# A change to a kernel

A Trainium2 kernel in Tile. Each change is traced through the code before it is run; then its result is given, and at the end why.

## The inputs

From the reference program:

~~~python
D_MODEL = 1024
BATCH = 1
SEQ = 512
DEPTH = 2
CTX_LEN = 256
GRID_W = 64
N_EVEN = (DEPTH + 1) // 2
N_ODD = DEPTH // 2
EPS = 1e-6
D_FOURIER = D_MODEL // 2
N_FOURIER_GROUPS = 4
FOURIER_GROUP_DIM = D_FOURIER // N_FOURIER_GROUPS
D_HYENA = D_MODEL // 2
HYENA_EMB_DIM = 33
HYENA_BANDS = (HYENA_EMB_DIM - 1) // 2
HYENA_FILTER_WIDTH = 64
HYENA_TARGET = 1e-2
HYENA_FAST_DECAY_PCT = 0.3
HYENA_SLOW_DECAY_PCT = 1.5
HYENA_MIN_DECAY = math.log(HYENA_TARGET) / HYENA_FAST_DECAY_PCT
HYENA_MAX_DECAY = math.log(HYENA_TARGET) / HYENA_SLOW_DECAY_PCT
MLA_HEADS = 16
Q_LORA_RANK = 256
KV_LORA_RANK = 128
QK_NOPE_DIM = 64
QK_ROPE_DIM = 32
V_HEAD_DIM = 64
QK_HEAD_DIM = QK_NOPE_DIM + QK_ROPE_DIM
ROPE_THETA = 10000.0
Q_BLOCK = 128
D_FF = 2816
kernel_name = 'hybrid_fourier_hyena_mla_dit_block'
~~~

The reference program's inputs, by name, type and shape:

~~~text
x: float32 [1, 512, 1024]
c: float32 [1, 1024]
ctx: float32 [1, 256, 1024]
c_ctx: float32 [1024]
norm1: float32 [2, 1024]
norm2: float32 [2, 1024]
w_mod: float32 [2, 1024, 6144]
b_mod: float32 [2, 6144]
ffn_w_up: float32 [2, 1024, 5632]
ffn_conv_w: float32 [2, 3, 2816]
ffn_conv_b: float32 [2, 2816]
ffn_w_down: float32 [2, 2816, 1024]
fh_w_in: float32 [1, 1024, 2048]
fh_w_out: float32 [1, 1024, 1024]
hy_conv_w: float32 [1, 3, 1536]
hy_conv_b: float32 [1, 1536]
hy_filt_w1: float32 [1, 33, 64]
hy_filt_b1: float32 [1, 64]
hy_filt_w2: float32 [1, 64, 64]
hy_filt_b2: float32 [1, 64]
hy_filt_w3: float32 [1, 64, 64]
hy_filt_b3: float32 [1, 64]
hy_filt_w4: float32 [1, 64, 1024]
hy_freq: float32 [1, 64]
hy_bias: float32 [1, 512]
mla_w_in: float32 [1, 1024, 416]
mla_q_a_norm: float32 [1, 256]
mla_w_uq: float32 [1, 256, 1536]
mla_kv_a_norm: float32 [1, 128]
mla_w_ukv: float32 [1, 128, 2048]
mla_q_norm: float32 [1, 96]
mla_k_norm: float32 [1, 96]
mla_w_o: float32 [1, 1024, 1024]
~~~

## The kernel

This version passes the check below. Parts that the changes do not touch are left out, as marked.

~~~python
import math
from contextlib import ExitStack
import numpy as np
import concourse.bass as bass
import concourse.tile as tile
from concourse import mybir
F32 = mybir.dt.float32
F32R = mybir.dt.float32r
BF16 = mybir.dt.bfloat16
I32 = mybir.dt.int32
AF = mybir.ActivationFunctionType
ALU = mybir.AluOpType
AX = mybir.AxisListType
PSUM = bass.MemoryType.PSUM
P = 128
D = 1024
KD = 8
T = 512
# ... lines 19 to 22 left out
TV = 768
NF = 22
GROUPS0 = ((0, 4), (4, 7), (7, 10), (10, 13), (13, 16), (16, 22))
PLAIN0 = 5
GROUPS1 = ((0, 4), (4, 10), (10, 16), (16, 22))
EPS = 1e-6
MAGIC = 12582912.0
# ... lines 30 to 37 stand in the diff
EV03:1 EV02:1 AR1:0 UK:2 EV12:1 KH0:2 KH1:2 VP41:0 KSQ:2 KL1:2 SC11:1 KL0:2 VE31:0 SC05:1 EV05:1 SC13:1 KS:2 EX00:0 SC01:1 EV11:1 UK:3 EV01:1 SC04:1
SC14:1 SU10:0 SU11:0 WD:2 KSQ:3 KS:3 EX10:0 PW0:0 PW1:0 PW2:0 EX11:0 VE41:0 RT2:1 ZS0:0 ZS1:0 EV04:1 KH0:3 ZS2:0 EV13:1 U1:2 MA0:1 EV14:1 U0:2 SC15:1
TR1:2 KL0:3 MC0:1 EV15:1 U0:3 MB0:1 TR0:2 MA1:1 MB1:1 QC0:2 PW3:0 QC1:2 MC1:1 PW4:0 U1:3 MD0:1 AR0:1 PW5:0 QL0:2 ZT:0 SC00:2 QL1:2 KH1:3 EV00:2 MD1:1
AR1:1 VP21:0 ZM:0 SC10:2 VE21:0 SC12:2 KL1:3 ZR:0 EV10:2 EV12:2 ZB:0 SC03:2 SC02:2 SU00:1 SU10:1 EV03:2 SC01:2 EV02:2 EX00:1 VP51:0 TR0:3 VE51:0 WA:3
EV01:2 SC04:2 SU11:1 QT0:2 TR1:3 EV04:2 EX10:1 SC05:2 PW0:1 PW1:1 QC0:3 PW2:1 SU01:1 TB0:2 TX0:2 SQ0:2 QL0:3 EX11:1 WD:3 QT1:2 EV05:2 MA0:2 RD0:2
SC13:2 SC11:2 EX01:1 MC0:2 DV:0 OH:0 MB0:2 ZS0:1 ZS1:1 SQ1:2 ZS2:1 XA1:7 MD0:2 AR0:2 EV13:2 OL:0 TB1:2 TX1:2 RD1:2 SC14:2 ZT:1 EV11:2 SU00:2 EV14:2
SC15:2 QC1:3 EV15:2 UK:4 KH1:4 MA1:2 EX00:2 QL1:3 SC01:3 KSQ:4 MB1:2 SC00:3 KH0:4 PW3:1 PW4:1 MC1:2 MD1:2 PW5:1 ZM:1 EV00:3 SC02:3 EV01:3 KL0:4 ZR:1
EV02:3 KL1:4 SU01:2 SC03:3 SC10:3 AR1:2 SU10:2 SC12:3 EV10:3 EV12:3 EV03:3 ZB:1 SU11:2 EX01:2 KS:4 DV:1 UK:5 SC05:3 KSQ:5 SC04:3 EX10:2 KS:5 EV05:3
XD1:7 RT2:2 EV04:3 EX11:2 SC11:3 SC14:3 KH0:5 OH:1 SC13:3 ZS0:2 EV11:3 MA0:3 ZS1:2 ZS2:2 PW0:2 OL:1 PW1:2 MB0:3 PW2:2 SC15:3 U0:4 EV13:3 EV14:3 MC0:3
U1:4 ZT:2 MA1:3 TR0:4 MD0:3 QC0:4 TR1:4 ZM:2 QC1:4 MB1:3 KL0:5 AR0:3 QL0:4 PW3:2 PW4:2 PW5:2 EV15:3 U1:5 QL1:4 U0:5 SC10:4 ZR:2 MC1:3 SC00:4 KH1:5
EV10:4 EV00:4 SC12:4 EV12:4 SC02:4 EV02:4 SU01:3 SC11:4 EV11:4 SU00:3 SC03:4 MD1:3 EV03:4 EX00:3 ZB:2 SC05:4 KL1:5 SC01:4 SC04:4 AR1:3 DV:2 EV04:4
QT0:3 SU10:3 SU11:3 TR1:5 EV01:4 MA0:4 EX10:3 TR0:5 TB0:3 EV05:4 TX0:3 PW0:3 PW1:3 PW2:3 MC0:4 SC13:4 EX11:3 QC0:5 QL0:5 SQ0:3 OH:2 MB0:4 MD0:4 QT1:3
AR0:4 RD0:3 EX01:3 SC15:4 ZS0:3 ZS1:3 TB1:3 ZS2:3 TX1:3 EV13:4 SU01:4 SQ1:3 OL:2 SC14:4 EV15:4 RD1:3 ZT:3 UK:6 ZM:3 SC00:5 EV14:4 QC1:5 MA1:4 QL1:5
SC03:5 KSQ:6 PW3:3 PW4:3 MC1:4 EX01:4 PW5:3 EV03:5 SC10:5 KH1:6 MB1:4 EV00:5 KH0:6 XA0:7 SU00:4 ZR:3 MD1:4 EV10:5 SC12:5 KL1:6 KS:6 EX00:4 EV12:5
AR1:4 ZB:3 SC01:5 KL0:6 EV01:5 UK:7 SC04:5 KSQ:7 SU11:4 SU10:4 EV04:5 EX11:4 SC11:5 KS:7 SC02:5 SC05:5 DV:3 EX10:4 EV02:5 RT2:3 OH:3 ZS0:4 EV05:5
MA0:5 ZS1:4 EV11:5 U0:6 MC0:5 OL:3 MB0:5 MD0:5 AR0:5 ZS2:4 ZT:4 U1:6 SC14:5 TR0:6 QC0:6 SC13:5 PW0:4 QL0:6 KH0:7 PW1:4 PW2:4 EV13:5 PW3:4 EV14:5 U1:7
KL0:7 U0:7 SC00:6 SC15:5 MA1:5 EV15:5 SU00:5 ZM:4 TR1:6 PW4:4 MB1:5 EV00:6 MC1:5 MD1:5 QC1:6 ZR:4 PW5:4 SC03:6 AR1:5 SC01:6 QL1:6 EX00:5 EV03:6 EV01:6
ZB:4 SC10:6 EV10:6 DV:4 SC02:6 EV02:6 SC11:6 EV11:6 SC04:6 SC05:6 TR0:7 SU11:5 SU10:5 EV04:6 EV05:6 SC13:6 SU01:5 SC14:6 EX10:5 MA0:6 XD0:7 PW0:5
PW1:5 EX01:5 MC0:6 EX11:5 PW2:5 ZS0:5 ZS1:5 QC0:7 MB0:6 KH1:7 ZS2:5 EV13:6 MD0:6 AR0:6 EV14:6 SC12:6 OH:4 QL0:7 SC15:6 KL1:7 WO10:7 EV12:6 SC00:7
EV15:6 MA1:6 MB1:6 EV00:7 OL:4 SC01:7 MC1:6 TR1:7 EV01:7 QC1:7 MD1:6 AR1:6 SC03:7 SU00:6 SC04:7 PW3:5 EX00:6 ZT:5 PW4:5 QL1:7 PW5:5 EV03:7 EV04:7
SC02:7 SC05:7 SU01:6 SC10:7 EV05:7 EV10:7 MA0:7 SU10:6 MC0:7 WO11:7 EV02:7 SC11:7 SC12:7 SC14:7 WO12:7 ZM:5 EX10:6 MB0:7 MD0:7 EV11:7 WO00:7 EV12:7
ZR:5 ZB:5 DV:5 OH:5 AR0:7 EX01:6 SC15:7 SU11:6 SC13:7 SU00:7 EX11:6 PW0:6 PW1:6 PW2:6 ZS0:6 ZS1:6 ZS2:6 EV13:7 WO13:7 WO14:7 EV14:7 SU01:7 MA1:7 MB1:7
WO01:7 WO02:7 EV15:7 MC1:7 MD1:7 AR1:7 EX00:7 OL:5 ZT:6 WO03:7 WO04:7 ZM:6 SU10:7 EX01:7 ZR:6 EX10:7 SU11:7 EX11:7 WO15:7 PW3:6 ZB:6 PW4:6 PW5:6 PW0:7
PW1:7 PW2:7 DV:6 OH:6 ZS0:7 ZS1:7 ZS2:7 OL:6 ZT:7 PW3:7 ZM:7 PW4:7 ZR:7 PW5:7 WO05:7 WO06:7 WO16:7 ZB:7 DV:7 OH:7 OL:7 WO07:7 WO17:7
"""
OPENING = "QT1:0 RO:0"
SPLIT = (0,1)
def _columns():
    names = [("n1_0", 8), ("n1_1", 8), ("n2_0", 8), ("n2_1", 8), ("bm_0", 48), ("bm_1", 48)]
    names += [(f"fcw{i}{k}", NF) for i in range(2) for k in range(3)]
    names += [(f"fcb{i}", NF) for i in range(2)]
    names += [(f"hcw{k}", 12) for k in range(3)] + [("hcb", 12)]
    names += [("fb1", 1), ("fb2", 1), ("fb3", 1), ("ffr", 1)]
    names += [("qan", 2), ("kvan", 1), ("kpg", 1)]
    off, o = {}, 0
# ... lines 73 to 78 left out
R3 WH3 U1 D0 U2 Ra WL3 WHa Rb P30 WLa MM05 P31 D1 R5 PMb0 PMb5 MM42 PMa5 U0 PMa0 P32 P33 HI5 LO5 PMb4 D2 PMb2 SB PMa4
# ... lines 80 to 219 left out
class Builder:
    def __init__(self, ctx, tc, I, out, dbg=None):
        self.ctx, self.tc, self.nc, self.I, self.out = ctx, tc, tc.nc, I, out
# ... lines 223 to 227 left out
    def pool(self, name, bufs=1, space=None, side=None):
        st = ExitStack()
        kw = {}
        if space is not None:
            kw["space"] = space
        if side is not None:
            kw["side"] = side
        kw["reuse_waits"] = "tile"
        p = st.enter_context(self.tc.tile_pool(name=name, bufs=bufs, **kw))
        self.stacks = getattr(self, "stacks", {})
        self.stacks[name] = st
        return p
    def close(self, name):
        self.stacks.pop(name).close()
    def t(self, pool, shape, dt=F32, tag=None, bufs=None):
        kw = {"bufs": bufs} if bufs is not None else {}
        return pool.tile(shape, dt, tag=tag, name=self.nm(tag), **kw)
# ... lines 245 to 254 left out
    def col(self, name, j=0):
        o, _ = COLS[name]
        return self.pcol[:, o + j : o + j + 1]
# ... lines 258 to 260 left out
    def hi(self, dst, src, scale=None):
        if scale is None:
            self.nc.scalar.activation(dst, src, AF.Copy)
        else:
            self.nc.scalar.activation(dst, src, AF.Copy, scale=scale)
    def lo(self, dst, src, hi, eng=None):
        (eng or self.nc.vector).tensor_tensor(dst, src, hi.bitcast(F32), op=ALU.subtract)
    def wload(self, src, n=1024):
        return self.wsplit(self.wraw(src, n), n)
    def wraw(self, src, n=1024):
        raw = self.t(self.W, [P, 1024], F32, "wr")
        self.nc.sync.dma_start(raw[:, :n], src)
        return raw
    def wsplit(self, raw, n=1024):
        h = self.t(self.W, [P, 1024], F32R, "wh")
        l = self.t(self.W, [P, 1024], F32R, "wl")
        self.hi(h[:, :n], raw[:, :n])
        self.lo(l[:, :n], raw[:, :n], h[:, :n])
        return h, l
    def mm3(self, out, wh, wl, xh, xl, start, stop, more=False):
        mmul = self.nc.tensor.matmul
        kw = {"skip_group_check": True} if more else {}
        mmul(out, wh, xh, start=start, stop=False, **kw)
        mmul(out, wh, xl, start=False, stop=False, **kw)
        mmul(out, wl, xh, start=False, stop=stop, **kw)
# ... lines 286 to 301 left out
    def setup(self):
        nc, I = self.nc, self.I
        self.P0 = self.pool("P0")
        self.W = self.pool("W", bufs=3)
# ... lines 306 to 313 left out
        self.ones32 = self.t(p, [P, 32], F32, "ones32")
        nc.vector.memset(self.ones32, 1.0)
# ... lines 316 to 348 left out
    def gemv_dve(self, i, jt, conds=(0, 1), raw=None, row=None):
        nc = self.nc
        raw = self.wraw(self.I["wmodT"][i, jt]) if raw is None else raw
        for j in conds:
# ... lines 353 to 355 left out
            nc.vector.tensor_tensor(self.mod[i][:, jt, j : j + 1], acc, self.col(f"bm_{i}", jt), op=ALU.add)
# ... lines 357 to 361 left out
    def norm(self, i, k, x, hh, hl, c0, n, tp):
# ... lines 363 to 366 left out
        def stat(d, pos=None, apart=False):
            pos = d if pos is None else pos
            sq = tp()
            nc.scalar.activation(sq[:, :n], x[d][:, c0 : c0 + n], AF.Square)
            if pos == 0:
                box["sq"] = sq
            elif pos == KD - 1 and apart:
                fold()
                box["sq"] = sq
            else:
                nc.vector.tensor_tensor(box["sq"][:, :n], box["sq"][:, :n], sq[:, :n], op=ALU.add)
        def fold():
            rt = self.ms()
            for b in range(nj):
                nc.tensor.matmul(rt[:, b : b + 1], box["sq"][:, P * b : P * b + P], self.ones32[:, 0:1], start=True, stop=True)
# ... lines 382 to 393 left out
        def spread(keep):
# ... lines 395 to 397 left out
            if keep:
                o = (tp if keep is True else keep)()
# ... lines 400 to 402 left out
        def scaled(d):
            A, B = self.A[i][k][:, j, :], self.mod[i][:, 24 * k : 24 * k + 8, j]
            u = box[d] = tp()
            nc.vector.scalar_tensor_tensor(u[:, :n], x[d][:, c0 : c0 + n], A[:, d : d + 1], box["R"][:, :n], op0=ALU.mult, op1=ALU.mult)
            return nc.scalar.activation(hh[d][:, c0 : c0 + n], u[:, :n], AF.Identity, bias=B[:, d : d + 1])
        def low(d):
            B = self.mod[i][:, 24 * k : 24 * k + 8, j]
            return nc.vector.scalar_tensor_tensor(hl[d][:, c0 : c0 + n], box.pop(d)[:, :n], B[:, d : d + 1], hh[d][:, c0 : c0 + n].bitcast(F32),
                                                  op0=ALU.add, op1=ALU.subtract)
        def apply(d, step=None):
            if step != 1:
                ins = scaled(d)
            if step != 0:
                ins = low(d)
            return ins
        return stat, fin, apply
    def norm_hook(self, first, second):
        s1, f1, a1 = first
        s2, f2, a2 = second
        def hook(stage, j, m):
# ... lines 423 to 429 left out
            else:
# ... lines 431 to 433 left out
                if j >= 4:
                    take(KD - 1)
# ... lines 436 to 438 left out
        def take(n):
            while len(taken) < min(n, len(done)):
                s2(done[len(taken)], len(taken), True)
                taken.append(1)
        def rest():
            take(KD)
# ... lines 445 to 447 left out
        rest.steps = take, f2, a2
# ... lines 449 to 453 left out
    def conv3(self, dst, src, w0, w1, w2, b, segs):
# ... lines 455 to 457 left out
        for a, m in segs:
            lo, hi = slice(a, a + m - 1), slice(a + 1, a + m)
            nc.vector.scalar_tensor_tensor(dst[:, hi], src[:, lo], w0, dst[:, hi], op0=ALU.mult, op1=ALU.add)
            nc.vector.scalar_tensor_tensor(dst[:, lo], src[:, hi], w2, dst[:, lo], op0=ALU.mult, op1=ALU.add)
    def sine(self, ps, b):
# ... lines 463 to 466 left out
        v.tensor_scalar(a[:, :n], ps[:, :n], b, self.col("ffr"), op0=ALU.add, op1=ALU.mult)
# ... lines 468 to 477 left out
    def filter_mlp(self):
        nc, I = self.nc, self.I
# ... lines 480 to 485 left out
        def layer(l, h, step):
# ... lines 487 to 491 left out
            if step == 1:
                return self.sine(h, self.col(f"fb{l + 1}"))
# ... lines 494 to 507 left out
    def mixer(self):
        nc, I = self.nc, self.I
# ... lines 510 to 517 left out
        tp = lambda: self.t(self.S2, [P, 512], F32, "s2")
# ... lines 519 to 526 left out
        (s1, f1, a1), (s2, f2, a2) = self.norm(0, 0, x, hh, hl, 0, T, tp), self.norm(0, 0, x, hh, hl, C0, C, tp)
# ... lines 528 to 531 left out
        with self.tc.manual_schedule(engines={ENG.PE, ENG.DVE, ENG.SP, ENG.Activation}):
            layer = self.filter_mlp()
            warm = tp()[:, 0:256]
# ... lines 535 to 540 left out
            win = [self.wraw(I["w_in"][m]) for m in range(3)]
# ... lines 542 to 716 left out
        tiles = {"c": "45", "x": "0123"}
# ... lines 718 to 802 left out
        def turn(i, f):
            pt = self.mm()
# ... lines 805 to 889 left out
        def T3():
            pt, f = self.mm(), k_["f"]
# ... lines 892 to 901 left out
        def SP(s, ft):
            nt, kp, km = (1, 4, 5) if s == "c" else (2, 0, 2)
# ... lines 904 to 1070 left out
    def res_proj(self, i, sec, src_h, src_l, nk, wsrc, x, parts, hook=None, keep=None, pre=None, there=False, off=CX, k0=0, spare={}):
# ... lines 1072 to 1075 left out
        def load(m):
            if m in spare:
# ... lines 1078 to 1081 left out
                for c, n, _, _ in l.parts:
                    self.lo(l[:, c : c + n], raw[:, c : c + n], h[:, c : c + n])
# ... lines 1084 to 1086 left out
            if keep and len(parts) > 1 and m < len(keep):
                raw = self.wraw(wsrc(m), 128 * nk)
                h, l = (t_[:, : 128 * nk] for t_ in keep[m])
                self.hi(h, raw[:, : 128 * nk])
                self.lo(l, raw[:, : 128 * nk], h)
                return h, l
            return self.wload(wsrc(m), 128 * nk)
# ... lines 1094 to 1097 left out
        for stage, part in enumerate(parts):
            if stage:
                ahead.clear()
            for j, m in enumerate(second if stage else range(KD)):
# ... lines 1102 to 1107 left out
                wh, wl = ws.get(m, (None, None))
                ps = pre if first else self.mm()
                ks = [k0] + [k for k in range(nk) if k != k0]
                for k in () if first else ks:
                    w = slice(128 * k, 128 * k + 128)
                    for a, n in part[:1]:
                        self.mm3(ps[:, a : a + n], wh[:, w], wl[:, w], src_h[k][:, a : a + n], src_l[k][:, a : a + n], k == ks[0], k == ks[-1])
                for a, n in part[1:]:
                    for k in ks:
                        w = slice(128 * k, 128 * k + 128)
                        self.mm3(ps[:, a : a + n], wh[:, w], wl[:, w], src_h[k][:, a : a + n], src_l[k][:, a : a + n], k == ks[0], k == ks[-1])
                lo_c, hi_c = part[0][0], part[-1][0] + part[-1][1]
                for c, a, b, o in ((0, 0, T, 0), (1, CX, TV, off - CX)):
# ... lines 1121 to 1125 left out
    def layer0(self):
        nc, I = self.nc, self.I
# ... lines 1128 to 1131 left out
        tp = lambda: self.t(nt, [P, 512], F32, "nt")
        x = [self.t(self.xp, [P, TV], F32, f"xr{d}") for d in range(KD)]
        for d in range(KD):
            nc.sync.dma_start(x[d][:, 0:512], I["xT"][d])
            nc.sync.dma_start(x[d][:, CX:TV], I["cxT"][d])
        H = []
        for r in range(2):
            H.append([self.t(hp, [P, 4, TV], F32R, f"h{r}{s}") for s in "hl"])
        hh, hl = [[H[d // 4][s][:, d % 4, :] for d in range(KD)] for s in range(2)]
        nhook, rest = self.norm_hook(self.norm(0, 1, x, hh, hl, 0, T, tp), self.norm(0, 1, x, hh, hl, CX, C, tp))
# ... lines 1142 to 1154 left out
        for f, q in ((0, 0), (0, 1), (1, 0)):
            raw = self.wraw(I["w_up"][0, f, q])
            first[f, q] = raw, self.wsplit(raw)
        for n in ("yb", "yc", "ya", "yfit"):
            self.close(n)
        self.close("xp")
        return self.up0(x, H, hh, hl, rest.steps, first, gl + [(1, jt, (0, 1) if jt < 16 else (0,)) for jt in range(48)])
    def up0(self, x, H, hh, hl, steps, first, gl):
        nc, I = self.nc, self.I
# ... lines 1164 to 1167 left out
        xd = [self.t(d0, [P, TV], F32, f"xq{m}") for m in range(KD)]
        self.close("psA")
# ... lines 1170 to 1175 left out
        W2 = TV // 2
        cols = slice(0, W2), slice(W2, TV)
        half = slice(0, 512), slice(512, 1024)
        pair2 = slice(0, 2), slice(2, 4)
        fc = lambda name, f: self.col(f"fc{name}", f)
# ... lines 1181 to 1189 left out
        with self.tc.manual_schedule(engines={ENG.PE, ENG.DVE, ENG.Activation, ENG.SP, ENG.Pool}):
            take, f2, a2 = steps
            wt.update({key: t_[1] for key, t_ in first.items()})
            R["wr"] = Ring([first[key][0] for key in ((0, 0), (0, 1), (1, 0))])
            for i, s in enumerate(("wh", "wl")):
# ... lines 1195 to 1198 left out
            for q in range(2):
                for k in range(KD):
                    piece(ps[0, q, 0], 0, q, 0, [k])
                    if (q, k) == (0, 0):
                        take(KD)
# ... lines 1204 to 1216 left out
            def buffers():
                self.close("nt0")
                self.close("x0p")
                tp = self.pool("tsum")
                TT = {}
                for j in (1, 2, 4):
                    TT[j] = [self.t(tp, [P, 4, W2], F32R, f"T{j}{s}") for s in "hl"]
# ... lines 1224 to 1226 left out
                up["eg"], up["ev"], up["fg"] = [self.t(fx, [P, TV], F32, n) for n in ("eg", "ev", "fg")]
                R["wr"].free += self.ring(self.pool("raws"), [P, 1024], "wx", 2).free
# ... lines 1229 to 1234 left out
                R["st"] = self.ring(self.pool("st"), [P, TV], "st", 2)
                ax = self.pool("actx", side="right")
                for n in range(6):
                    self.t(ax, [P, 2 * TV], F32R, f"act{n}")
                self.t(ax, [P, 104], F32, "apad")
                R["act"] = Slots([lambda n=n: self.t(ax, [P, 2 * TV], F32R, f"act{n}") for n in range(6)])
# ... lines 1241 to 1247 left out
            def high(key, src, n=1024, rings=("wh", "wl")):
                wt[key] = [R[rings[0]].get(1), None]
                self.hi(wt[key][0][:, :n], src)
            def lower(key, src, n=1024, rings=("wh", "wl")):
                wt[key][1] = R[rings[1]].get(1)
                self.lo(wt[key][1][:, :n], src, wt[key][0][:, :n])
            def drop(key, rings=("wh", "wl")):
# ... lines 1255 to 1260 left out
            def HG(f):
                high((f, 0), raw[f, 0])
# ... lines 1263 to 1266 left out
            def HV(f):
                high((f, 1), raw[f, 1])
# ... lines 1269 to 1316 left out
            def TL(j, h):
                b = up["B"][-j]
                src = F(tt[j])[:, 2 * h * W2 : (2 * h + 2) * W2].rearrange("p (a b) -> p a b", b=W2)
                self.lo(b[1][:, pair2[h], b[2]], src, b[0][:, pair2[h], b[2]])
# ... lines 1321 to 1334 left out
            def HA(f):
                high((f, 2), raw[f, 1][:, half[1]], 512, ("bh", "bl"))
            def DA(f):
                lower((f, 2), raw[f, 1][:, half[1]], 512, ("bh", "bl"))
            def H1(f):
                high((f, 3), raw[f, 1])
# ... lines 1341 to 1343 left out
            def H4(f):
                high((f, 4), raw[f, 0])
# ... lines 1346 to 1401 left out
            def CC(f):
                taps(f, CX, TV)
# ... lines 1404 to 1413 left out
            def AH(f):
                acts[f] = R["act"].get(1)
                self.hi(acts[f][:, 0:TV], up["fg"])
            def AL(f):
                self.lo(acts[f][:, TV : 2 * TV], up["fg"], acts[f][:, 0:TV])
            width = lambda g: 128 * (GROUPS0[g][1] - GROUPS0[g][0])
            rings = lambda g: ("wh", "wl") if g == NL else ("bh", "bl")
            def LW(g, m):
                load(("d", g, m), I[f"w_dy{g}"][m], 1, width(g))
            def HW(g, m):
                high(("d", g, m), raw["d", g, m][:, : width(g)], width(g), rings(g))
# ... lines 1425 to 1427 left out
            def down(out, g, m, fs, c, n):
                a, b = GROUPS0[g]
                h, l = wt["d", g, m]
                for f in fs:
                    w, t_ = slice(128 * (f - a), 128 * (f - a) + 128), acts[f]
                    self.mm3(out, h[:, w], l[:, w], t_[:, c : c + n], t_[:, TV + c : TV + c + n], f == a, f == b - 1)
# ... lines 1434 to 1461 left out
            def XA(g, m):
# ... lines 1463 to 1467 left out
                nc.scalar.activation(s[:, CX:TV], p[1][:, CX - W2 : W2], AF.Identity, scale=gate(1))
# ... lines 1469 to 1486 left out
            for n in ("st", "wB", "raws", "fx", "tsum", "h0p"):
                self.close(n)
# ... lines 1489 to 1494 left out
            tp = lambda: self.t(nt, [P, 512], F32, "nt")
            x = [self.t(self.xp, [P, TV], F32, f"xr{d}") for d in range(KD)]
# ... lines 1497 to 1504 left out
            kp = self.pool("keep")
            kept = {m: [self.t(kp, [P, TV], F32R, f"k{m}{s}") for s in "hl"] for m in (7, 6, 5, 4, 3)}
            s1, f1, a1 = self.norm(1, 0, x, hh, hl, 0, 512, tp)
            s2, f2, a2 = self.norm(1, 0, x, hh, hl, CX, C, tp)
            done, taken = [], []
            def take(n):
                while len(taken) < min(n, len(done)):
                    s2(done[len(taken)], len(taken), True)
                    taken.append(1)
# ... lines 1514 to 1516 left out
            def split(m):
                h, l = wt["d", NL, m] = kept[m]
                r = raw["d", NL, m][:, :TV]
                self.hi(h, r)
                self.lo(l, r, h)
# ... lines 1522 to 1549 left out
                    get(m + 4)
                if m < 3:
                    for h in range(2):
                        add(m, ps["d", NL, m][h], 256 * h, 256 * h + 256, 0)
                else:
                    add(m, p, 0, 512, 0)
            self.make_A(1, 1, (0,))
# ... lines 1557 to 1565 stand in the diff
                down(p[:, 0:C], NL, j, range(a, a + 2), CX, C)
                if mid:
                    mid()
                down(p[:, 0:C], NL, j, range(a + 2, b), CX, C)
                slot[j] = wt["d", NL, j]
                return p
            def ctx(j, p):
                add(j, p, CX, TV, 1)
                done.append(j)
            p = row(0)
# ... lines 1576 to 1602 stand in the diff
        return x, hh, hl, (take, f2, a2), aw
    def attention(self, x, hh, hl, steps, aw):
        nc, I = self.nc, self.I
        v = nc.vector
        ENG = mybir.EngineType
        sg = ((0, 512), (512, 256))
# ... lines 1609 to 1612 left out
        kv, qa_ = self.t(pa, [P, 2 * TV], F32R, "kvh"), self.t(pa, [P, 2 * T], F32R, "qah")
        self.latent = kv[:, 0:1024], qa_
        kvh, kvl = kv[:, 0:TV], kv[:, TV : 2 * TV]
# ... lines 1616 to 1618 left out
        K = [[[self.t(pa, [P, TV], F32R if split(a, r) else F32, f"K{a}{r}{q}") for q in range(2 if split(a, r) else 1)] for r in range(2)] for a in range(2)]
# ... lines 1620 to 1624 left out
        pt = self.pool("pt", bufs=2, side="right")
        tp = lambda: self.t(pt, [P, 512], F32, "pt", 5)
        wp = self.wraw(I["w_pe"], 512)
        nc.sync.dma_start(msk, I["amsk"])
        rk = self.t(pt, [64, TV], F32, "ropeK", 1)
        nc.sync.dma_start(rk, I["ropeK"])
        nc.sync.dma_start(tabm, I["ropeM"])
        nc.sync.dma_start(tabx, I["ropeX"])
        gg = [self.t(pt, [P, 128], F32, "gg", 2) for _ in range(2)]
# ... lines 1634 to 1637 left out
        take, f2, a2 = steps
        def squares(srcs, n):
            sq = [tp() for _ in srcs]
            for s, src in zip(sq, srcs):
                nc.scalar.activation(s[:, :n], src, AF.Square)
            return sq, n
        def turn(groups, nfeat):
            rt = self.ms()
            j = 0
            for sq, n in groups:
                for b in range(n // P):
                    for i, s in enumerate(sq):
                        nc.tensor.matmul(rt[:, j : j + 1], s[:, P * b : P * b + P], self.ones32[:, 0:1], start=i == 0, stop=i == len(sq) - 1)
# ... lines 1651 to 1656 left out
        def spread(r, j0, n):
# ... lines 1658 to 1660 left out
            o = tp()
            nc.scalar.copy(o[:, :n], R[:, :n])
            return o
        def scaled(src, n, gain, R):
            u = tp()
            v.scalar_tensor_tensor(u[:, :n], src, gain, R[:, :n], op0=ALU.mult, op1=ALU.mult)
            return u
        with self.tc.manual_schedule(engines={ENG.PE, ENG.DVE, ENG.Activation, ENG.Pool}):
            pqa, pkv, ppe = [self.mm() for _ in range(3)]
            def qa(k, ms=(0, 1)):
                for m in ms:
                    wh, wl = aw[f"qa{m}"]
                    w = slice(128 * k, 128 * k + 128)
                    self.mm3(pqa[:, 512 * m : 512 * m + 512], wh[:, w], wl[:, w], hh[k][:, 0:T], hl[k][:, 0:T], k == 0, k == KD - 1)
# ... lines 1675 to 1679 left out
            take(KD)
            qa(5, (0,))
            f2(tp, 0)
            wph, wpl = self.t(pt, [P, 512], F32R, "whpe", 1), self.t(pt, [P, 512], F32R, "wlpe", 1)
            self.hi(wph, wp[:, :512])
            self.lo(wpl, wp[:, :512], wph)
# ... lines 1686 to 1691 left out
            f2(tp, 1)
            kv = aw["kv"]
            kx = lambda k: down(pkv, kv[0], kv[1], P, k, 0, T)
            kc = lambda k: down(pkv, kv[0], kv[1], P, k, 512, 256)
            px = lambda k: down(ppe, wph, wpl, 64, k, 0, T)
            pc = lambda k: down(ppe, wph, wpl, 64, k, 512, 256)
# ... lines 1698 to 1719 left out
            u = [scaled(pqa[:, 512 * m : 512 * m + 512], T, self.col("qan", m), Rq) for m in range(2)]
            for m in range(2):
                self.hi(qah[m], u[m])
            for m in range(2):
                self.lo(qal[m], u[m], qah[m])
            wq = {0: self.wload(I["w_uq"][0][:, :768], 768)}
            ck.append(squares([pkv[:, CX : CX + C]], C))
            px(6)
            px(7)
            rkv = turn(ck, P)
            for k in range(KD):
# ... lines 1731 to 1753 stand in the diff
                pass
            pairs, two = [Pair() for _ in range(KD)], [Pair() for _ in range(KD // 2)]
            for p, c in enumerate(pairs):
                c.s, c.i = two[p // 2], p % 2
                c.qT, c.ps, c.S, c.m, c.vp = {}, {}, {}, {}, {}
            for c in two:
                c.q = {}
            wo = {}
            def QT(c, s, g):
                ps = c.q[g] = K2.get(3)
                wh, wl = wq[s]
                for t_ in range(2):
                    for k in range(2):
                        r, w = slice(256 * g + 128 * t_, 256 * g + 128 * t_ + 128), slice(384 * k, 384 * k + 384)
                        self.mm3(ps[:, 512 * t_ : 512 * t_ + 384], qah[k][:, r], qal[k][:, r], wh[:, w], wl[:, w], k == 0, k == 1)
            QT(two[0], 0, 0)
            self.close("psA")
# ... lines 1771 to 1777 left out
            def RO(c, p):
                for j, c in enumerate(tok):
                    nc.tensor.matmul(rt[:, j : j + 1], sq[:, c : c + 128], self.ones32[0:32, 0:1], start=True, stop=True)
                for ps, (a, m) in zip(prot, sg):
                    nc.tensor.matmul(ps[:, :m], rot, kp[:, a : a + m], start=True, stop=True)
            def RS(c, p):
# ... lines 1784 to 1788 left out
            def RX(c, p, a):
                rows = slice(64, 128)
                for r in range(2):
# ... lines 1792 to 1794 left out
                    else:
                        for ps, (o, m) in zip(prot, sg):
                            self.hi(K[a][r][0][rows, o : o + m], ps[rows, :m])
                            if split(a, r):
                                self.lo(K[a][r][1][rows, o : o + m], ps[rows, :m], K[a][r][0][rows, o : o + m])
                for ps in prot:
                    S1.put(ps)
            pq = self.pool("pq")
            hold = self.t(self.W, [P, 1024], F32R, "wr")
            self.scr = self.t(pq, [P, 32], F32, "padq")[:, 0:1]
            def heads(c, g):
                return c.q[g].rearrange("p (t f) -> p t f", t=2)[:, :, 0:384]
            def SQ(c, s, g):
                c.qs = self.t(pq, [P, TV], F32, "sq", 1)
                nc.scalar.activation(c.qs.rearrange("p (t f) -> p t f", t=2), heads(c, g), AF.Square)
                K2.put(c.q[g])
            def TB(c, s, g):
                if g == 0:
                    c.t = self.t(pq, [P, 4, 4, 128], F32, "t2")
                v.tensor_tensor(c.t[:, 2 * g : 2 * g + 2, :, 0:96], heads(c, g).rearrange("p t (a f) -> p t a f", a=4),
                                tabm[:, 2 * g : 2 * g + 2, :].rearrange("p t (o f) -> p t o f", o=1).to_broadcast([P, 2, 4, 96]), op=ALU.mult)
                K2.put(c.q[g])
            def TX(c, s, g):
                v.tensor_tensor(c.t[:, 2 * g : 2 * g + 2, :, 96:128], heads(c, g).rearrange("p t (a f) -> p t a f", a=4)[:, :, :, 64:96],
                                tabx[:, 2 * g : 2 * g + 2, :].rearrange("p t (o f) -> p t o f", o=1).to_broadcast([P, 2, 4, 32]), op=ALU.mult)
                K2.put(c.q[g])
            def RD(c, s, g):
                if g == 0:
                    c.d = self.t(self.sm, [P, 24], F32, "rd_s")
                v.tensor_reduce(c.d[:, 8 * g : 8 * g + 8], c.qs.rearrange("p (a f) -> p a f", a=8), AX.X, ALU.add)
            def UK(c, p):
                c.k = K2.get(5 if split(1, c.i) else 4)
                w = slice(128 * p, 128 * p + 128)
                for a, m in sg:
                    self.mm3(c.k[:, a : a + m], wuk[0][:, w], wuk[1][:, w], kvh[:, a : a + m], kvl[:, a : a + m], True, True)
            def KSQ(c, p):
                c.ks = self.t(pq, [P, TV], F32, "sq", 1)
                nc.scalar.activation(c.ks, c.k[:, :TV], AF.Square)
                K2.put(c.k)
            def KH(c, p, a):
                self.hi(K[a][p % 2][0][0:64, :], c.k[64 * a : 64 * a + 64, :TV])
                K2.put(c.k)
            def KL(c, p, a):
                k = K[a][p % 2]
                self.lo(k[1][0:64, :], c.k[64 * a : 64 * a + 64, :TV], k[0][0:64, :])
                K2.put(c.k)
            def KS(c, p):
# ... lines 1842 to 1846 left out
            def RT(c, s, m):
                a, b = ((0, 28), (28, 40), (0, 40))[m]
                x = self.t(pq, [P, 40], F32, "nrt_s", 2)
                if a == 0:
                    v.tensor_scalar(x[:, 0:16], c.d[:, 0:16], 1.0 / 96, EPS, op0=ALU.mult, op1=ALU.add)
                    c.r = self.t(pq, [P, 40], F32, "rks", 2)
# ... lines 1853 to 1855 left out
                self.rsqrt(pq, x[:, a:b], b - a, c.r[:, a:b], 40)
# ... lines 1857 to 1864 left out
            def QC(c, p, a):
                q = self.t(pq, [P, T], F32R if split(a, c.i) else F32, "q1") if a else hold[:, 512:1024]
# ... lines 1867 to 1869 left out
            def QL(c, p, a):
                q = hold[:, 0:512] if a else self.t(pq, [P, T], F32R, "ql0")
                self.lo(q, c.ps[a], c.qT[a][0])
# ... lines 1873 to 1887 left out
            def MA(c, p, a):
                m = c.m[a] = self.t(pq, [P, 2, T], F32, f"mx{a}")
# ... lines 1890 to 1901 left out
            def EX(c, p, a, h):
                nc.scalar.activation(c.S[a, h], c.S[a, h], AF.Exp)
            def XT(c, p):
                nc.scalar.activation(self.scr, self.ones32[:, 0:1], AF.Exp)
            def VP(c, p, j, q):
                ps = c.vp[j, q] = (S1 if q and j < 3 else PV).get(1)
                w = slice(512 * q, 512 * q + 512)
                self.mm3(ps, kvh[:, tok[j] : tok[j] + 128], kvl[:, tok[j] : tok[j] + 128], wv[0][:, w], wv[1][:, w], True, True)
# ... lines 1910 to 1923 left out
            def ZS(c, p, i):
                if i == 0:
                    c.zz = PV.get(1)
                for a in range(2):
                    for h in range(2):
                        o = 64 * a + 32 * h
                        nc.tensor.matmul(c.zz[o : o + 32, :], self.ones32, c.S[a, h][:, i, :], start=i == 0, stop=i == 2, tile_position=(0, o))
                        SS.put(c.S[a, h])
            def ZT(c, p):
                c.z = self.t(self.W, [P, 1024], F32, "wr")
# ... lines 1934 to 1936 left out
            def ZR(c, p):
                c.zr = self.t(pq, [P, 16], F32, "zr")
# ... lines 1939 to 1948 left out
            def OL(c, p):
                self.lo(Ol[p], c.O, Oh[p])
            def WA(c, s):
                raw = self.wraw(I["w_uq"][s][:, :768], 768)
                h, l = self.t(self.W, [P, 1024], F32R, "wh"), self.t(self.W, [P, 1024], F32R, "wl")
# ... lines 1954 to 1956 left out
            def WD(c, s):
                h, l = wq[s]
                self.lo(l[:, :768], c.raw[:, :768], h[:, :768])
            def XA(c, p, m):
                raw = self.wraw(I["w_o"][m])
                h, l = self.t(self.W, [P, 1024], F32R, "wh"), self.t(self.W, [P, 1024], F32R, "wl")
                self.hi(h, raw)
                wo[m] = h, l, raw
            def XD(c, p, m):
                h, l, raw = wo[m]
                self.lo(l, raw, h)
# ... lines 1968 to 1973 left out
            ops = dict(QT=QT, SQ=SQ, TB=TB, TX=TX, RD=RD, UK=UK, KSQ=KSQ, KH=KH, KL=KL, KS=KS, RT=RT, U=U, TR=TR, QC=QC, QL=QL, SC=SC, EV=EV,
                       MA=MA, MB=MB, MC=MC, MD=MD, AR=AR, SU=SU, EX=EX, VP=VP, VE=VE, PW=PW, ZS=ZS, ZT=ZT, ZM=ZM, ZR=ZR, ZB=ZB, DV=DV, OH=OH, OL=OL,
                       WA=WA, WD=WD, XA=XA, XD=XD, WO=WO, RO=RO, RS=RS, RX=RX, XT=XT)
            by_two = ("QT", "SQ", "TB", "TX", "RD", "RT", "WA", "WD")
            def run(order):
                for token in order.split():
                    name, p = token.split(":")
                    f, p = name.rstrip("0123456789"), int(p)
                    args = [int(n) for n in name[len(f):]]
                    ops[f]((two if f in by_two else pairs)[p], p, *args)
            run(OPENING)
            self.dbg("lat", kvh, kvl, qah, qal)
            self.close("pt")
            self.gap("gap", 320, side="right")
            pO = self.pool("pO", side="right")
            Ol = [self.t(pO, [P, T], F32R, f"Ol{p}") for p in range(KD)]
            Oh = [self.t(pO, [P, T], F32R, f"Oh{p}") for p in range(KD)]
            Sp = self.pool("Sp")
            SS = self.ring(Sp, [P, 3, T], "S", 7)
            run(ORDER)
        self.dbg("V", V)
        self.dbg("O", Oh, Ol)
        self.close("Sp")
        self.close("pq")
        self.close("pV")
        return Oh, Ol, xd, wo["ps"]
    def layer1(self, x, hh, hl, steps, aw):
        nc, I = self.nc, self.I
        v = nc.vector
        ENG = mybir.EngineType
        oh, ol, xd, pre = self.attention(x, hh, hl, steps, aw)
# ... lines 2005 to 2010 left out
        tp = lambda: self.t(nt, [P, 512], F32, "nt")
# ... lines 2012 to 2016 left out
        def load(name):
            raw[name] = self.wraw(I["w_o"][name] if isinstance(name, int) else I["w_up"][1, name[0], name[1]])
        def split(name):
            if name in (2, 3, 7, (1, 0), (1, 1)):
                wt[name] = self.wsplit(raw.pop(name))
            elif name == (0, 1):
                h, l = wt[name] = self.latent
                r = raw.pop(name)
                self.hi(h, r)
                self.lo(l, r, h)
            else:
# ... lines 2028 to 2030 left out
                self.lo(l, r, h)
# ... lines 2032 to 2034 left out
        with self.tc.manual_schedule(engines={ENG.PE, ENG.DVE, ENG.Activation, ENG.SP}):
# ... lines 2036 to 2044 left out
            self.close("psB")
            self.ps = self.pool("psA", space=PSUM)
            self.ms()
            (s1, f1, a1), (s2, f2, a2) = [self.norm(1, 1, x, hh, hl, c, 256, tp) for c in (0, 256)]
# ... lines 2049 to 2067 left out
            for m in range(2, KD):
                ps = row(m, 0)
                name, raws, rows = ahead[m]
                split(name)
                for r in raws:
# ... lines 2073 to 2144 left out
        self.close("psA")
    def up1(self, x, B, there):
        nc, I = self.nc, self.I
        v = nc.vector
        for n in ("pO", "gap", "pa", "wo", "wgap", "nt"):
            self.close(n)
        tp = self.pool("tsum")
        TT = {j: [self.t(tp, [P, 1024], F32R, f"T{j}{s}") for s in "hl"] for j in (1, 2, 3, 4)}
# ... lines 2153 to 2161 left out
        fc = lambda name, f: self.col(f"fc{name}", f)
        def pair(key, src, n=1024):
            h = wt[key] = [self.t(self.W, [P, 1024], F32R, "wh"), None]
            self.hi(h[0][:, :n], src[:, :n])
        def rest(key, src, n=1024):
            h = wt[key]
            h[1] = self.t(self.W, [P, 1024], F32R, "wl")
            self.lo(h[1][:, :n], src[:, :n], h[0][:, :n])
# ... lines 2170 to 2173 left out
        def LG(f):
            raw[f, 0] = self.wraw(I["w_up"][1, f, 0])
        def LV(f):
            raw[f, 1] = self.wraw(I["w_up"][1, f, 1])
# ... lines 2178 to 2225 left out
        def TL(j, h):
            self.lo(TT[j][1][:, half[h]], tt[j][:, half[h]], TT[j][0][:, half[h]])
# ... lines 2228 to 2240 left out
        def DA(f):
            self.lo(wt[f, 2][1], raw[f, 1][:, half[1]], wt[f, 2][0])
# ... lines 2243 to 2308 left out
        def AL(f):
            self.lo(acts[f][:, 512:1024], fg[f], acts[f][:, 0:512])
        width = lambda g: 128 * (GROUPS1[g][1] - GROUPS1[g][0])
        def LW(g, m):
            raw["d", g, m] = self.wraw(I[f"w_dx{g}"][m], width(g))
# ... lines 2314 to 2347 left out
        for n in ("a2", "agap", "actx", "fx", "tsum"):
            self.close(n)
    def build(self):
# ... lines 2351 to 2353 left out
        for n in ("xres", "h2p", "fit", "dx", "d0", "dr", "sm", "W", "P0"):
            self.close(n)
# ... lines 2356 to 2361 left out
def constants():
# ... lines 2363 to 2431 left out
    rk = np.zeros((64, TV))
    rk[:, :T] = np.concatenate([co, si])
    rk[:32, CX:TV] = 1.0
    c["ropeK"] = rk
# ... lines 2436 to 2525 left out
    I = {k: nc.dram_tensor(k, a.shape, mybir.dt.from_np(a.dtype), kind="ExternalInput").ap() for k, a in arrs.items()}
# ... lines 2527 to 2533 left out
~~~

## The check

Each version is built for the chip and then run in the instruction-level simulator with its race detector on. The run must end, and the outputs must be finite and agree with the reference within bounds. A version can fail by a data race, a semaphore race, a deadlock, NaN or inf, wrong values, a read of memory that it has not written, or a refusal by the build. The simulator fills memory that was never written with NaN and refuses most reads of bytes that still belong to an earlier tile. Tile gives a tile its slot at its first write; tiles of one tag take their slots in the order in which the code first writes them, while other ready work may be reordered; a deadlock over slots is found when the kernel is built. The race detector takes semaphore waits and drains, with what follows from them, as order. Queue order serves between TensorE's matmuls and transposes, except in the row-tile case below; on another engine it does not order a compute instruction's write after an earlier compute instruction's read, whatever the distance. It also counts as data races, when nothing orders them, two engines on one PSUM bank and 32-partition quadrant, reads included; two matmuls from different row tiles of one tiling mode into one bank and quadrant; and two Pool instructions in which different Q7 cores both read or both write the same 16 partitions, the cores being counted from each operand's start partition. A wait on an engine's compute instruction covers its earlier compute instructions. Most reads of SBUF or PSUM bytes last written under another tensor's name are refused, padding included.

## Change 1, to the kernel above

~~~diff
--- before.py
+++ after.py
@@ -30,8 +30,9 @@
 TWO_PI = 2.0 * math.pi
 PI_LO = float(np.nextafter(np.float32(math.pi), np.float32(0)))
 ORDER = """
-SQ0:0 TB0:0 TX0:0 SQ1:0 TB1:0 TX1:0 VP10:0 VP30:0 VE10:0 RD0:0 VE30:0 UK:0 RX1:0 RD1:0 RX0:0 WA:1 RS:0 XT:0 KSQ:0 KH0:0 KL0:0 KS:0 VP01:0 KH1:0
-RT0:0 VP40:0 VE40:0 KL1:0 WD:1 VE01:0 VP11:0 VP00:0 VP20:0 VE11:0 U0:0 TR0:0 U1:0 UK:1 TR1:0 VE00:0 QC0:0 QL0:0 VP50:0 KSQ:1 QC1:0 KH0:1 SC00:0 SC03:0
+SQ0:0 TB0:0 TX0:0 SQ1:0 TB1:0 TX1:0 RS:0 VP10:0 RX1:0 UK:0 VP01:0 VP30:0 KSQ:0 RD0:0 RX0:0 RD1:0 VE10:0 KH0:0 KS:0 RT0:0 KH1:0
+VE01:0 VE30:0 KL0:0 VP40:0 VP11:0 KL1:0 VE40:0 VE11:0 U0:0 WA:1 VP00:0 VP20:0 TR0:0 WD:1 U1:0 UK:1 TR1:0 VE00:0 QC0:0 QL0:0 VP50:0
+KSQ:1 QC1:0 KH0:1 SC00:0 SC03:0
 KH1:1 EV00:0 EV03:0 QL1:0 KS:1 VE20:0 SC01:0 U0:1 SC02:0 EV01:0 SC05:0 EV02:0 EV05:0 KL1:1 SC04:0 VE50:0 EV04:0 KL0:1 SC10:0 RT1:0 TR0:1 U1:1 QC0:1
 SC12:0 MA0:0 MC0:0 MB0:0 QT0:1 EV10:0 MD0:0 EV12:0 QL0:1 SQ0:1 TR1:1 SC11:0 EV11:0 TB0:1 SC13:0 EV13:0 VP31:0 SC15:0 EV15:0 TX0:1 SC14:0 QT1:1 RD0:1
 AR0:0 SC00:1 QC1:1 SU01:0 EV14:0 QL1:1 EX01:0 SQ1:1 MA1:0 MB1:0 TB1:1 TX1:1 SC10:1 RD1:1 EV00:1 MC1:0 EV10:1 SC02:1 MD1:0 SC03:1 SU00:0 WA:2 SC12:1
@@ -1557,9 +1558,11 @@
             R["mm"].free = [p for p in R["mm"].free if not any(p is q for q in banks[1:3])]
             aw, slot = {}, {}
             raws = {"qa0": self.wraw(I["w_qa"][0]), "qa1": self.wraw(I["w_qa"][1]), "kv": self.wraw(I["w_kv"])}
-            def latent(name, j):
-                h, l = aw[name] = slot[j]
-                self.hi(h, raws[name])
+            def high(name, j):
+                aw[name] = slot[j]
+                self.hi(slot[j][0], raws[name])
+            def low(name):
+                h, l = aw[name]
                 self.lo(l, raws[name], h)
             def row(j, mid=None):
                 p = R["mm"].get(1)
@@ -1576,27 +1579,32 @@
             s1(7)
             ctx(0, p)
             f1(step=0)
-            latent("qa0", 0)
+            high("qa0", 0)
+            low("qa0")
             p = row(1)
             q = row(2, lambda: f1(step=1))
             a1(0, 0)
             a1(1, 0)
+            high("qa1", 1)
             a1(0, 1)
             ctx(1, p)
             ctx(2, q)
             for j in range(3, KD):
                 p = row(j)
+                take(j - 2)
                 a1(j - 1, 0)
                 a1(j - 2, 1)
                 if j == 3:
-                    latent("qa1", 1)
-                take(j - 1)
+                    low("qa1")
+                if j == 5:
+                    high("kv", 2)
                 ctx(j, p)
+            take(KD - 2)
             a1(7, 0)
             a1(6, 1)
             take(KD - 1)
             a1(7, 1)
-            latent("kv", 2)
+            low("kv")
             for n in ("keep", "kgap", "actx", "sbp", "psC"):
                 self.close(n)
             self.ps = self.pool("psA", space=PSUM)
@@ -1731,23 +1739,27 @@
                 pc(k)
             rkv = root(*rkv)
             wuk = self.wload(I["w_uk"])
+            rawv = self.wraw(I["w_v"])
+            wv = self.t(self.W, [P, 1024], F32R, "wh"), self.t(self.W, [P, 1024], F32R, "wl")
+            self.hi(wv[0], rawv)
+            nc.scalar.activation(tp()[:, 0:1], self.ones32[:, 0:1], AF.Exp)
+            sq = self.t(pt, [32, TV], F32, "sqpe", 1)
+            nc.scalar.activation(sq, ppe[0:32, :TV], AF.Square)
+            kp = self.t(pt, [64, TV], F32, "kp", 1)
+            v.scalar_tensor_tensor(kp, ppe[0:64, :TV], self.col("kpg")[0:64, :], rk, op0=ALU.mult, op1=ALU.mult)
             Rk = [spread(rkv, 0, T), spread(rkv, 4, C)]
             parts = ((slice(0, T), T, 0), (slice(CX, CX + C), C, 1))
             uk_ = [scaled(pkv[:, s], n, self.col("kvan"), Rk[j]) for s, n, j in parts]
             for s, n, j in parts:
                 self.hi(kvh[:, s], uk_[j][:, :n])
                 self.lo(kvl[:, s], uk_[j][:, :n], kvh[:, s])
+            self.lo(wv[1], rawv, wv[0])
             self.close("xres")
             for n in ("h2c", "hgap", "h2p", "hfit"):
                 self.close(n)
             self.close("nt")
             pV = self.pool("pV")
             V = self.t(pV, [P, 6, 1024], F32, "V")
-            sq = self.t(pt, [32, TV], F32, "sqpe", 1)
-            nc.scalar.activation(sq, ppe[0:32, :TV], AF.Square)
-            kp = self.t(pt, [64, TV], F32, "kp", 1)
-            v.scalar_tensor_tensor(kp, ppe[0:64, :TV], self.col("kpg")[0:64, :], rk, op0=ALU.mult, op1=ALU.mult)
-            wv = self.wload(I["w_v"])
             first = self.mm()
             K2 = Ring([first])
             class Pair:
~~~

### Trace

1. The diff, hunk by hunk.
 - ORDER: the first two lines are resequenced. `XT:0` is gone, `RS:0` moves up, `UK:0`, `VP01:0` and `KSQ:0` move ahead of `RD0:0 RX0:0 RD1:0`, and `WA:1` and `WD:1` move later. Tags touched include `sq`, `rd_s`, `t2`, `wr`/`wh`/`wl`, and the K2, S1 and PV rings.
 - `latent` becomes `high` (ACT) and `low` (DVE), over `slot[j]` and `raws`.
 - Layer-0 tail: `high("qa1", 1)`, `low("qa1")`, `high("kv", 2)` and `low("kv")` are spread out, and the `take` counts shift.
 - Attention: `w_v` load and hi move up, its lo follows the kv splits, a dummy Exp into a `pt` tile is added, and `sqpe` and `kp` move up.

2. Token count in ORDER. Old pair-0 tokens: SQ, TB and TX twice each, VP10, VP30, VE10, RD0, VE30, UK, RX1, RD1, RX0, RS, KSQ, KH0, KL0, KS, VP01, KH1, RT0, VP40, VE40, KL1, VE01, VP11, VP00, VP20, VE11, and on to SC03. All reappear except `XT:0`. XT wrote only `self.scr` with an Exp of `ones32`, whose value nothing printed reads. Nothing is lost by count.

3. Question: does every tile in the moved section keep its readers ahead of the next tile of its tag? `SQ` does `c.qs = self.t(pq, [P, TV], F32, "sq", 1)` and `KSQ` does `c.ks = self.t(pq, [P, TV], F32, "sq", 1)`. Both use tag `sq` in pool `pq` with one slot. `RD` reads `c.qs` by `v.tensor_reduce`.
 - Old order: SQ0, SQ1, then RD0, RD1, then KSQ. SQ1 rebinds `c.qs`, so both RDs read SQ1's tile. The first tile has no reader and leaves at once. KSQ's tile came after both RDs.
 - New order: SQ0, SQ1, RS, VP10, RX1, UK, VP01, VP30, KSQ, RD0, RX0, RD1.
 The rebinding in SQ1 gives RD0 group 1's squares in both versions, so it is no difference of this change.

4. What KSQ now needs. Its `nc.scalar.activation(c.ks, c.k[:, :TV], AF.Square)` is the first write of the third `sq` tile. The one slot is held by SQ1's tile until all its accessors are done, and these are SQ1, RD0 and RD1. So KSQ on ACT must wait for RD1 on DVE, although RD1 is written later in the code. The tile cannot be read after release, so RD1 cannot simply follow KSQ.

5. Can RD1 run before KSQ? The block is `self.tc.manual_schedule(engines={ENG.PE, ENG.DVE, ENG.Activation, ENG.Pool})`, so ACT and DVE keep the written order.
 - ACT: SQ0, SQ1, ACT work of RX1, KSQ, ACT work of RX0, and so on.
 - DVE: TB0, TX0, TB1, TX1, DVE work of RS and RX1, RD0, DVE work of RX0, RD1.
 RD0 needs only SQ1 and earlier DVE work, so it can pass KSQ if the two engines' streams are taken separately.

6. RD1 sits behind RX0. The printed branch of RX does `self.hi(K[a][r][0][rows, o : o + m], ps[rows, :m])` on ACT, then `self.lo(K[a][r][1][rows, ...], ps[rows, :m], K[a][r][0][rows, ...])` on DVE under `split(a, r)`. Tokens such as KL0:0, KL1:0, KL0:1 and KL1:1 index `k[1]`, so split holds for both a and both parities. The branch condition (lines 1792 to 1794) is left out. Each RX ends with `for ps in prot: S1.put(ps)`, which fits RX0 and RX1 both reading `prot`.

7. Follow the cycle where RX0 takes the printed branch. DVE's RX0 lo needs ACT's RX0 hi. That hi stands on ACT behind KSQ. KSQ needs the `sq` slot, which needs RD1. RD1 stands on DVE behind RX0's lo. The loop is KSQ → RD1 → RX0 lo → RX0 hi → KSQ, and no engine can break it. If instead a builder places the instructions of the manual block strictly one after another, KSQ meets the full slot even sooner, with RD0 still to come. Either way this is a wait over a slot, found at build. Under the old order RD1 and RX0 both came before or independent of KSQ, so no such loop existed.

8. Is a second slot anywhere for `sq`? The fifth argument of `self.t` is `bufs=1` in both SQ and KSQ, and no other ring is used. The suspicion stands.

9. K2 and S1 for the rest of the reorder: `QT` gets 3 uses, returned by SQ, TB and TX before UK's get, as before. The K2 uses of UK are returned by KSQ, KH0, KH1, KL0 and KL1, all before `UK:1`. `VP01` takes S1 (q=1, j=0) and now stands before RX0's put. The ring size is left out, so that get cannot be settled.

10. `high`/`low`: `slot[1]` is set in `row(1)` and `slot[2]` in `row(2)`, both before `high("qa1", 1)` and `high("kv", 2)` at j=5. `low` takes `aw[name]` set by its `high`. The contexts' matmuls on those slots are traced earlier, so Tile adds the write-after-read waits. This closes.

11. `take`: at j=3, `done` holds 0, 1, 2 and `take(1)` reaches one. At j=7 `take(5)` runs with seven done. After the loop `take(6)`, then `take(7)`; the eighth is met by attention's `take(KD)`. Positions stay in order, with no index past `done`.

12. `w_v`: order of `wr`, `wh`, `wl` tiles is still w_uq, w_uk, w_v, three of each for `bufs=3`. `self.lo(wv[1], rawv, wv[0])` follows the hi. The dummy Exp writes one column of a `pt` tile that nobody reads, from `ones32`, which setup memsets. `sq` and `kp` read `ppe` after `pc(k)`, and `rk` is loaded earlier. VP reads `wv` only later. These are clean.

13. Weighing: the moved `KSQ:0` ahead of `RD0:0` and `RD1:0` on a one-slot tag is the deciding fault. It needs RX0's ACT half behind KSQ, which the printed branch gives, though its condition is unseen. It is fixed by the engine orders and is met at build, before any value is computed. The forecast is a deadlock over the `sq` slot.

Verdict before the run: it deadlocks (chance of passing: 12 in 100).

### Result

The version deadlocked.

~~~text
DeadlockException: Deadlock detected!
Tile sq_1246_9084 (needed by I-9085, InstActivation from kernel.py::1844) is waiting for a slot of tag 'sq' of pool 'pq' (bufs=1); all of that tag's slots are held by sq_1245_9057.
If the tiles on a line above must be live at the same time, raise bufs= for their tag or give some of them another tag.
  line 2540, in kernel: with tile.TileContext(nc) as tc:
~~~

## Trying a fix

Steps 4 and 7 found it. Waiting sq_1246_9084, needed by activation I-9085 at line 1844, is `c.ks` of `KSQ:0`. Holder sq_1245_9057 is `c.qs` of `SQ1:0`, kept for `RD0:0` and `RD1:0`. `KSQ:0` must follow `RD1:0`; later pairs already keep this order.

~~~diff
--- before.py
+++ after.py
@@ -31,5 +31,5 @@
 PI_LO = float(np.nextafter(np.float32(math.pi), np.float32(0)))
 ORDER = """
-SQ0:0 TB0:0 TX0:0 SQ1:0 TB1:0 TX1:0 RS:0 VP10:0 RX1:0 UK:0 VP01:0 VP30:0 KSQ:0 RD0:0 RX0:0 RD1:0 VE10:0 KH0:0 KS:0 RT0:0 KH1:0
+SQ0:0 TB0:0 TX0:0 SQ1:0 TB1:0 TX1:0 RS:0 VP10:0 RX1:0 UK:0 VP01:0 VP30:0 RD0:0 RX0:0 RD1:0 KSQ:0 VE10:0 KH0:0 KS:0 RT0:0 KH1:0
 VE01:0 VE30:0 KL0:0 VP40:0 VP11:0 KL1:0 VE40:0 VE11:0 U0:0 WA:1 VP00:0 VP20:0 TR0:0 WD:1 U1:0 UK:1 TR1:0 VE00:0 QC0:0 QL0:0 VP50:0
 KSQ:1 QC1:0 KH0:1 SC00:0 SC03:0
~~~

Both reductions now precede `KSQ:0`, so the single `sq` slot is free when its activation runs, and `KS:0` still follows it. Use counts of `K2` stay the same. The remaining risk is a second fault hidden by the first: the early `VP01:0` on `S1`, the unprinted bodies of `RS` and `KS`, or the moved `w_v` and `kv` splits. None shows a cycle in the printed code, so passing is likely. Chance of passing: 85 in 100.

The patched version passed the check.

The run confirms that written order on the one-slot `sq` tag was the fault, and shows no second one; it does not show which loop closed, and it was not on a chip. The patch cures the fault for the check. It gives up `KSQ:0` ahead of the two reductions and of `RX0:0`, which stands between them; the rest of the new order stays. Another place to mend is `RD0:0` behind `SQ1:0`: it still reads group 1's squares, which the check's bounds let pass.

## Why change 1 failed

The deciding rule is that a tag's slot passes on only after the accessors of the earlier tile. That `manual_schedule` keeps each engine's written order is inferred; no printed line or message states it. Before the change, `RD0:0` and `RD1:0` both stood ahead of `KSQ:0`, which protected these lines. The loop through `RX0` is likely; its branch condition is left out.

On a chip. The build stops while the instructions are being ordered, so no program exists and nothing reaches a chip.

The trace in hindsight. Steps 3, 4 and 7 decided it: one `sq` slot, the tile of `SQ1:0` still to be read by `RD1:0`, and `KSQ:0` written ahead of it.

Steps 6 and 7 rested on the branch condition of `RX`, which is left out; neither the message nor the passing run shows whether the loop ran through `RX0` or through strict order. Step 9 left open `VP01` ahead of `RX0`; the patched version keeps `VP01:0` before `RX0:0` and passes, so that order is not a fault there. The places that steps 10 to 12 cleared stand unchanged in the patched version. Step 3's remark that `RD0` reads group 1's squares holds for the patched version too.

To carry over. When tokens of a hand-ordered schedule are moved, list for each tag, whatever its number of slots, the accessors of the tile whose slot the next tile will take, and check that no engine must pass that next tile's first write before one of those accessors, or work it waits for, can run.
